# A change to a kernel

A Trainium2 kernel in Tile. Each change is traced through the code before it is run; then its result is given, and at the end why.

## The inputs

From the reference program:

~~~python
D_MODEL = 1024
BATCH = 1
SEQ = 512
DEPTH = 1
ROPE_THETA = 500000.0
EPS = 1e-6
Q_BLOCK = 128
D_FF = 2816
MLA_HEADS = 8
MLA_Q_RANK = 256
MLA_KV_RANK = 128
MLA_NOPE = 64
MLA_ROPE = 32
MLA_V = 64
MLA_WIDTH = MLA_HEADS * MLA_V
DIFF_HEADS = 4
DIFF_HEAD_DIM = 64
DIFF_ROT = DIFF_HEAD_DIM // 4
DIFF_WIDTH = DIFF_HEADS * 2 * DIFF_HEAD_DIM
IN_SPLITS = (MLA_Q_RANK, MLA_KV_RANK, MLA_ROPE, DIFF_WIDTH, DIFF_WIDTH, DIFF_WIDTH, D_MODEL, D_MODEL)
IN_COLS = sum(IN_SPLITS)
kernel_name = "hybrid_mla_diffattn_gated_macaron"
_first_inputs = setup_inputs
_narrow_inputs = setup_inputs
~~~

The reference program's inputs, by name, type and shape:

~~~text
x: float32 [1, 512, 1024]
positions: int32 [1, 512]
ffn1_norm: float32 [1, 1024]
ffn1_w_gate: float32 [1, 1024, 2816]
ffn1_w_up: float32 [1, 1024, 2816]
ffn1_w_down: float32 [1, 2816, 1024]
mix_norm: float32 [1, 1024]
w_in: float32 [1, 1024, 4000]
mla_q_norm: float32 [1, 256]
mla_w_uq: float32 [1, 256, 768]
mla_kv_norm: float32 [1, 128]
mla_w_ukv: float32 [1, 128, 1024]
diff_lam_q1: float32 [1, 64]
diff_lam_k1: float32 [1, 64]
diff_lam_q2: float32 [1, 64]
diff_lam_k2: float32 [1, 64]
diff_subln: float32 [1, 128]
w_proj_mla: float32 [1, 512, 1024]
w_proj_diff: float32 [1, 512, 1024]
w_out: float32 [1, 1024, 1024]
ffn2_norm: float32 [1, 1024]
ffn2_w_gate: float32 [1, 1024, 2816]
ffn2_w_up: float32 [1, 1024, 2816]
ffn2_w_down: float32 [1, 2816, 1024]
final_norm: float32 [1024]
~~~

## The kernel

This version passes the check below. Parts that the changes do not touch are left out, as marked.

~~~python
import math
from contextlib import ExitStack
import concourse.bass as bass
import concourse.tile as tile
from concourse import mybir
from concourse._compat import with_exitstack
F32 = mybir.dt.float32
F32R = mybir.dt.float32r
I32 = mybir.dt.int32
AF = mybir.ActivationFunctionType
ALU = mybir.AluOpType
AX = mybir.AxisListType
P = 128
T = 512
NB = T // P
DM = 1024
KT = DM // P
FF = 2816
FT = FF // P
EPS = 1e-6
NH = 8
NOPE = 64
ROPE = 32
VD = 64
DH = 4
HD = 64
ROT = 16
MLA_SCALE = (NOPE + ROPE) ** -0.5
DIFF_SCALE = HD ** -0.5
LAM_INIT = 0.8 - 0.6 * math.exp(-0.3 * 0)
TWO_PI = 2.0 * math.pi
C1 = 6.28125
C2 = TWO_PI - C1
PI_LO = 3.1415925
MAGIC = 12582912.0
RSQRT_MAGIC = float(0x5F3759DF)
BIG = 1e30
BF16 = mybir.dt.bfloat16
EN = mybir.EngineType
WARM = 8
CUT = 448
MLA_LAG = 3
MLA_FILL = (2, 2, 3, 3)
DIFF_FILL = (2, 3, 3, 4)
def as_f32(ap):
    return ap.bitcast(F32)
@with_exitstack
def hybrid_layer_kernel(ctx: ExitStack, tc: tile.TileContext, x, positions,
# ... lines 49 to 54 left out
    nc = tc.nc
    vec, act, pool, pe = nc.vector, nc.scalar, nc.gpsimd, nc.tensor
    const = ctx.enter_context(tc.tile_pool(name="const", bufs=1))
    small = ctx.enter_context(tc.tile_pool(name="small", bufs=4))
    wraw = ctx.enter_context(tc.tile_pool(name="wraw", bufs=1))
    wspl = ctx.enter_context(tc.tile_pool(name="wspl", bufs=3))
    psum = ctx.enter_context(tc.tile_pool(name="psum", bufs=2, space=bass.MemoryType.PSUM))
    BANKS = dict(gb=2, sc=3, tp=2, pv=1)
    def bank(tag="gb"):
        return psum.tile([P, T], F32, name="bank_" + tag, tag=tag, bufs=BANKS[tag])
    ident = const.tile([P, P], F32, name="ident")
    pool.memset(ident, 1.0)
    pool.affine_select(out=ident, in_=ident, compare_op=ALU.is_equal, fill=0.0, base=0,
                       pattern=[[-1, P]], channel_multiplier=1)
    ones = const.tile([P, 1], F32, name="ones")
    pool.memset(ones, 1.0)
    RAW = 2 * KT * 2 * P
    raws = [wraw.tile([P, RAW], F32, name="raw")]
    turns = [0, 0]
    def space(a, b):
        n = 0 if len(raws) > 1 else 1
        j, turns[n] = turns[n], 1 - turns[n]
        flat = raws[0][:, j * RAW // 2:j * RAW // 2 + a * b] if n else raws[j][:, 0:a * b]
        return flat.rearrange("p (a b) -> p a b", a=a)
    def load(view, eng=None):
        _, a, b = view.shape
        t = space(a, b)
        (eng or nc.sync).dma_start(out=t, in_=view)
        return t
    def split(src, eng=None):
        shape = list(src.shape)
        hi = wspl.tile(shape, F32R, name="whi", tag="whi")
        lo = wspl.tile(shape, F32R, name="wlo", tag="wlo")
        act.copy(hi, src)
        (eng or vec).tensor_tensor(out=lo, in0=src, in1=as_f32(hi), op=ALU.subtract)
        return hi, lo
    def kview(w, c0, c1):
        return w[0].rearrange("(a p) n -> p a n", p=P)[:, :, c0:c1]
    def mm3(ps, wh, wl, xh, xl, start, stop):
        pe.matmul(ps, wl, xh, start=start, stop=False)
        pe.matmul(ps, wh, xh, start=False, stop=False)
        pe.matmul(ps, wh, xl, start=False, stop=stop)
    def gemm(ps, whl, sel, xs):
        wh, wl = whl
        n = len(xs)
        for k, (xh, xl) in enumerate(xs):
            mm3(ps, sel(wh, k), sel(wl, k), xh, xl, k == 0, k == n - 1)
    def gemm_steps(ps, whl, sel, xs):
        wh, wl = whl
        n = len(xs)
        for k, (xh, xl) in enumerate(xs):
            mm3(ps, sel(wh, k), sel(wl, k), xh, xl, k == 0, k == n - 1)
            if k < n - 1:
                yield
    def kcols(w, k):
        return w[:, k, :]
# ... lines 111 to 114 left out
    def load_gains(where, group, eng):
        rows = sum(n for _, _, n in group)
        grow = where.tile([rows, P], F32, name="grow", tag=f"grow{rows}")
        r0 = 0
        for ap, name, n in group:
            eng.dma_start(out=grow[r0:r0 + n, :], in_=ap.rearrange("o (a p) -> (o a) p", p=P))
            r0 += n
        return grow
    def turn_gains(group, grow):
        rows = grow.shape[0]
        gc = const.tile([P, rows], F32, name="gc", tag=f"gc{rows}")
        ps = bank("pv")
        pe.transpose(ps[:, 0:rows], grow, ident[0:rows, 0:rows])
        vec.tensor_copy(gc, ps[:, 0:rows])
        r0 = 0
        for _, name, n in group:
            gains[name] = gc[:, r0:r0 + n]
            r0 += n
    def gain(name, k):
        return gains[name][:, k:k + 1]
    def rsqrt_cols(ssq, inv_n, n, name):
        v = small.tile([P, n], F32, name="rs_v")
        vec.tensor_scalar(out=v, in0=ssq, scalar1=inv_n, scalar2=EPS, op0=ALU.mult, op1=ALU.add)
        i = small.tile([P, n], I32, name="rs_i")
        vec.tensor_scalar(out=i, in0=v.bitcast(I32), scalar1=1, scalar2=None, op0=ALU.logical_shift_right)
        y = small.tile([P, n], F32, name=name, tag="rs_y")
        vec.tensor_scalar(out=y.bitcast(I32), in0=i, scalar1=-1.0, scalar2=RSQRT_MAGIC,
                          op0=ALU.mult, op1=ALU.add)
        h = small.tile([P, n], F32, name="rs_h")
        vec.tensor_scalar(out=h, in0=v, scalar1=-0.5, scalar2=None, op0=ALU.mult)
        for _ in range(3):
            t = small.tile([P, n], F32, name="rs_t")
# ... lines 147 to 150 left out
    def bcast_cols(r):
        ps = bank("sc")
        for tb in range(NB):
            pe.matmul(ps[:, tb * P:(tb + 1) * P], r[:, tb:tb + 1].broadcast_to([P, P]), ident,
                      start=True, stop=True)
        return ps
    def ssq_cols(sq):
        ps = bank("sc")
        for tb in range(NB):
            pe.matmul(ps[:, tb:tb + 1], sq[:, tb * P:(tb + 1) * P], ones, start=True, stop=True)
        return ps[:, 0:NB]
    Rb = const.tile([P, T], F32, name="Rb")
    dram = ctx.enter_context(tc.tile_pool(name="dram", bufs=1, space=bass.MemoryType.DRAM))
    x1d = dram.tile([KT, P, T], F32, name="x1d")
    xg_stack = ExitStack()
    xgp = xg_stack.enter_context(tc.tile_pool(name="xgp", bufs=1))
    ffn1_stack = ExitStack()
    xpool = ffn1_stack.enter_context(tc.tile_pool(name="xpool", bufs=1))
    xt = xpool.tile([P, KT, T], F32, name="xt")
    def new_x():
        return [[xgp.tile([P, KT // 2, T], F32R, name=f"x{part}{i}") for part in "hl"] for i in range(2)]
    def x_parts(X):
        return [(X[k % 2][0][:, k // 2, :], X[k % 2][1][:, k // 2, :]) for k in range(KT)]
    def gain_split(X, k, src, gain):
        xh, xl = (t[:, k // 2, :] for t in X[k % 2])
        act.activation(xh, src, AF.Copy, scale=gain)
        vec.scalar_tensor_tensor(out=xl, in0=src, scalar=gain, in1=as_f32(xh), op0=ALU.mult, op1=ALU.subtract)
    def set_R(r):
        ps = bcast_cols(r)
        vec.tensor_copy(Rb, ps)
    def ffn_pools(stack):
        names = (("work", 1), ("tt", 1), ("sums", 2))
        return [stack.enter_context(tc.tile_pool(name=n, bufs=b)) for n, b in names]
    raws.append(ffn1_stack.enter_context(tc.tile_pool(name="fraw", bufs=1)).tile([P, RAW], F32, name="fraw"))
    ffn1_pools = ffn_pools(ffn1_stack)
    with tc.tile_pool(name="xnat", bufs=1) as xnp:
        xn = xnp.tile([P, NB, DM], F32, name="xn")
        xv = x[0].rearrange("(b p) d -> p b d", p=P)
        grow1 = load_gains(xnp, gain_groups[0], act)
        grow2 = load_gains(xnp, gain_groups[1], pool)
        early = []
        for c in range(4):
            cs = slice(c * 256, (c + 1) * 256)
            nc.sync.dma_start(out=xn[:, :, cs], in_=xv[:, :, cs])
            if c == 0:
                early.append(load(kview(ffn1_w_gate, 0, P)))
        early.append(load(kview(ffn1_w_up, 0, P)))
        warm = xnp.tile([P, T], BF16, name="warm")
        vec.memset(warm, 0.0)
        with tc.manual_schedule(engines={EN.PE, EN.Activation, EN.DVE}):
            ps_first = [bank(), bank()]
            first_w = [[xnp.tile([P, KT, P], F32R, name=f"first_{n}{j}") for n in ("hi", "lo")] for j in range(2)]
            X = new_x()
            xg = x_parts(X)
            tps = {}
            def turn(*ks):
                for k in ks:
                    ps = tps[k] = bank(("sc", "tp", "sc", "tp", "sc", "pv", "sc", "tp")[k])
                    for tb in range(NB):
                        pe.transpose(ps[:, tb * P:(tb + 1) * P], xn[:, tb, k * P:(k + 1) * P], ident)
            def first_gemm(j, *ks):
                wh, wl = first_w[j]
                for k in ks:
                    mm3(ps_first[j], wh[:, k, :], wl[:, k, :], xg[k][0], xg[k][1], k == 0, k == KT - 1)
            def split_x(*ks):
                for k in ks:
                    gain_split(X, k, tps[k], gain("ffn1", k))
            def split_w(j, halves=(0, 1)):
                wh, wl = first_w[j]
                for h in halves:
                    ks = slice(4 * h, 4 * h + 4)
                    act.copy(wh[:, ks, :], early[j][:, ks, :])
                    vec.tensor_tensor(out=wl[:, ks, :], in0=early[j][:, ks, :], in1=as_f32(wh[:, ks, :]),
                                      op=ALU.subtract)
            def keep_x(*ks):
                for k in ks:
                    act.copy(xt[:, k, :], tps[k])
            for _ in range(WARM):
                pe.matmul(ps_first[1], warm[:, 0:P], warm, start=True, stop=True)
            turn(0, 1)
            turn_gains(gain_groups[0], grow1)
# ... lines 232 to 250 left out
            ssq = small.tile([P, NB], F32, name="ssq0")
            for tb in range(NB):
                junk = xnp.tile([P, DM], F32, name="junk", tag=f"junk{tb % 2}")
# ... lines 254 to 260 left out
        subg = const.tile([P, 1], F32, name="subg")
        vec.tensor_scalar(out=subg, in0=gain("sub", 0), scalar1=1.0 - LAM_INIT, scalar2=None, op0=ALU.mult)
    def sumsq_add(work, acc, k, src):
        if k == 0:
            vec.tensor_tensor(out=acc, in0=src, in1=src, op=ALU.mult)
        else:
            sq = work.tile([P, T], F32, name="sq", tag="w", bufs=6)
            act.activation(sq, src, AF.Square)
            vec.tensor_tensor(out=acc, in0=acc, in1=sq, op=ALU.add)
    HT = T // 2
    EIGHT = ("gb", "sc", "tp", "gb", "sc", "tp", "sc", "pv")
    turn8 = iter(lambda n=[0]: EIGHT[(n.__setitem__(0, n[0] + 1) or n[0] - 1) % 8], None)
    def bank8():
        return bank(next(turn8))
    def halves(ps):
        return ps.rearrange("p (g t) -> p g t", g=2)
    def hidden(work, hp, G):
        hh = hp.tile([P, 4, HT], F32R, name="hh")
        hl = hp.tile([P, 4, HT], F32R, name="hl")
        act.copy(hh, G)
        vec.tensor_tensor(out=hl, in0=G, in1=as_f32(hh), op=ALU.subtract)
        return hh, hl
    def plain_finish(work, G, s, ps_g, ps_u):
        g = work.tile([P, T], F32, name="g", tag="w", bufs=6)
        u = work.tile([P, T], F32, name="u", tag="w", bufs=6)
        vec.tensor_tensor(out=g, in0=ps_g, in1=Rb, op=ALU.mult)
        act.activation(g, g, AF.Silu)
        vec.tensor_tensor(out=u, in0=ps_u, in1=Rb, op=ALU.mult)
        vec.scalar_tensor_tensor(out=G[:, 2 * s:2 * s + 2, :].rearrange("p a t -> p (a t)"), in0=g, scalar=0.5,
                                 in1=u, op0=ALU.mult, op1=ALU.mult)
    def new_G(work):
        return work.tile([P, 4, HT], F32, name="G")
    class Operands:
        def __init__(self, ttp, sums, X, xhat):
            B = [[xhat[:, i::2, j * HT:(j + 1) * HT] for j in range(2)] for i in range(2)]
            new = lambda nm: [ttp.tile([P, KT // 2, HT], F32R, name=f"{nm}{part}") for part in "hl"]
            place = lambda i, j: [t[:, :, j * HT:(j + 1) * HT] for t in X[i]]
            self.t = {"B11": place(0, 0), "T1": place(0, 1), "B21": place(1, 0), "B22": place(1, 1),
                      "T2": new("t2"), "T3": new("t3"), "T4": new("t4")}
            self.B, self.sums = B, sums
        def put(self, name, src):
            hi, lo = self.t[name]
            act.copy(hi, src)
            vec.tensor_tensor(out=lo, in0=src, in1=as_f32(hi), op=ALU.subtract)
        def early(self):
            B, new = self.B, lambda nm: self.sums.tile([P, KT // 2, HT], F32, name=nm, tag="S")
            t3 = new("sum_t3")
            vec.tensor_tensor(out=t3, in0=B[1][1], in1=B[0][1], op=ALU.subtract)
            vec.tensor_tensor(out=B[0][1], in0=B[0][1], in1=B[0][0], op=ALU.subtract)
            self.put("T3", t3)
            t2 = new("sum_t2")
            vec.tensor_tensor(out=t2, in0=B[1][1], in1=B[0][1], op=ALU.subtract)
            self.put("T2", t2)
            t4 = new("sum_t4")
            vec.tensor_tensor(out=t4, in0=B[1][0], in1=t2, op=ALU.subtract)
            self.put("T4", t4)
        def late(self):
            for name, (i, j) in (("B11", (0, 0)), ("T1", (0, 1)), ("B21", (1, 0)), ("B22", (1, 1))):
                self.put(name, self.B[i][j])
    def strassen_pair(work, sums, ops, raw, G):
        A = [[raw[:, :, j::2, (1 - i) * P:(2 - i) * P] for j in range(2)] for i in range(2)]
        shape = [P, 2, KT // 2, P]
        def new(nm):
            return sums.tile(shape, F32, name=nm, tag="S")
        def product(ps, w, t, first):
            (wh, wl), (th, tl) = w, ops.t[t]
            for g in range(2):
                o = ps[:, g * HT:(g + 1) * HT]
                for k in range(KT // 2):
                    n = g == 0 and k == 0
                    last = g == 1 and k == KT // 2 - 1
                    pe.matmul(o, wl[:, g, k, :], th[:, k, :], start=first and n, stop=False, skip_group_check=True)
                    pe.matmul(o, wh[:, g, k, :], th[:, k, :], start=False, stop=False, skip_group_check=True)
                    pe.matmul(o, wh[:, g, k, :], tl[:, k, :], start=False, stop=last, skip_group_check=True)
        def keep(ps, nm):
            t = work.tile([P, T], F32, name=nm, tag="w", bufs=6)
            act.copy(t, ps)
            return t
        C = work.tile([P, 3, T], F32, name="C")
        a = bank8()
        product(a, split(A[0][0]), "B11", True)
        p1 = keep(a, "p1")
        s1 = new("s1")
# ... lines 344 to 346 left out
        c = bank8()
        product(c, split(s1), "T1", True)
        p5 = keep(c, "p5")
        product(a, split(s2), "T2", False)
        u2 = keep(a, "u2")
        b = bank8()
        product(b, split(A[0][1]), "B21", True)
        vec.tensor_tensor(out=C[:, 1, :], in0=b, in1=p1, op=ALU.add)
        vec.tensor_tensor(out=A[1][0], in0=A[0][0], in1=A[1][0], op=ALU.subtract)
        product(a, split(A[1][0]), "T3", False)
        u3 = keep(a, "u3")
        vec.tensor_tensor(out=C[:, 0, :], in0=u3, in1=p5, op=ALU.add)
        vec.tensor_tensor(out=A[0][0], in0=A[0][1], in1=s2, op=ALU.subtract)
        product(c, split(A[0][0]), "B22", False)
        vec.tensor_tensor(out=C[:, 2, :], in0=c, in1=u2, op=ALU.add)
        product(a, split(A[1][1]), "T4", False)
        av = halves(a)
        act.activation(G[:, 1:4, :], C[:, :, 0:HT], AF.Silu)
# ... lines 365 to 369 left out
    def load_pair(w_gate, w_up, m):
        raw = space(2 * KT, 2 * P).rearrange("p (g k) c -> p g k c", g=2)
        for g, w in enumerate((w_gate, w_up)):
            nc.sync.dma_start(out=raw[:, g], in_=kview(w, 2 * m * P, (2 * m + 2) * P))
        return raw
    NPAIR = FT // 2
    PLAIN = 2
    def ffn_up(pools, hp, w_gate, w_up, X, xsrc, xhat, gname, r, first, extra, down):
# ... lines 378 to 381 left out
        for m in range(PLAIN):
            G = new_G(work)
# ... lines 384 to 414 left out
        for m in range(PLAIN, NPAIR):
            if extra is not None:
                extra(m)
            G = new_G(work)
# ... lines 419 to 423 left out
    rc = const.tile([P, 20], F32, name="rc")
    pool.dma_start(out=rc, in_=rope_const)
    tabd = [dram.tile([P, T], F32, name=f"tabd{j}") for j in range(5)]
    wk1, ttp1, sums1 = ffn1_pools
    def rope_table(m):
# ... lines 429 to 432 left out
        pos = wk1.tile([P, T], I32, name="pos", tag="w", bufs=6)
        pool.dma_start(out=pos, in_=positions[0].partition_broadcast(P))
        a = wk1.tile([P, T], F32, name="ang", tag="w", bufs=6)
        kk = wk1.tile([P, T], F32, name="kk", tag="w", bufs=6)
# ... lines 437 to 446 left out
        vec.tensor_scalar(out=kk, in0=kk, scalar1=c[:, 2:3], scalar2=c[:, 3:4], op0=ALU.mult, op1=ALU.add)
        pool.dma_start(out=tabd[j], in_=kk)
    def hview(h, s):
        return [t[:, 2 * s:2 * s + 2, :].rearrange("p a t -> p (a t)") for t in h]
    wd1 = ffn1_w_down[0].rearrange("(a p) n -> p a n", p=P)
    def down1(pairs, each=None):
# ... lines 453 to 455 left out
        for n2 in range(KT // 2):
            pss = [bank8(), bank8()]
            ns = slice(n2 * 256, (n2 + 1) * 256)
            if each:
                raw = fraw[:, n2 % 2 * RAW // 2:][:, 0:nf * 256].rearrange("p (a b) -> p a b", a=nf)
# ... lines 461 to 463 left out
            for c0 in range(0, nf, 4):
                c1 = min(c0 + 4, nf)
                wh, wl = split(raw[:, c0:c1, :])
                for s in range(2):
                    cs = slice(s * P, (s + 1) * P)
                    for f in range(c0, c1):
                        mm3(pss[s], wh[:, f - c0, cs], wl[:, f - c0, cs], *hb[f], f == 0, f == nf - 1)
# ... lines 471 to 475 left out
    with tc.tile_pool(name="h1", bufs=3) as hp:
        with tc.tile_pool(name="xhat", bufs=1) as xhp:
            xhat = xhp.tile([P, KT, T], F32, name="xhat1")
            hs = ffn_up(ffn1_pools, hp, ffn1_w_gate, ffn1_w_up, X, xt, xhat, "ffn1", r0, ps_first, rope_table, down1)
        X = new_x()
        xg = x_parts(X)
        acc = wk1.tile([P, T], F32, name="acc", bufs=1)
        def after1(k):
            pool.dma_start(out=x1d[k], in_=xt[:, k, :])
            gain_split(X, k, xt[:, k, :], gain("mix", k))
            sumsq_add(wk1, acc, k, xt[:, k, :])
# ... lines 487 to 489 left out
    r1c = const.tile([P, NB], F32, name="r1c")
# ... lines 491 to 494 left out
    tcs = tbl.enter_context(tc.tile_pool(name="tcs", bufs=1, side="right"))
    tbl_a = ExitStack()
    tqk = tbl_a.enter_context(tc.tile_pool(name="tqk", bufs=1, side="right"))
    cmask = tcs.tile([P, T], F32, name="cmask")
    pool.memset(cmask, 0.0)
    pool.affine_select(out=cmask[:, T - P:T], in_=cmask[:, T - P:T], compare_op=ALU.is_ge, fill=-BIG,
                       base=0, pattern=[[-1, P]], channel_multiplier=1)
    tables = [(tqk if j < 3 else tcs).tile([P, T], F32, name=f"table{j}") for j in range(5)]
# ... lines 503 to 506 left out
    ymp = mix.enter_context(tc.tile_pool(name="ymp", bufs=NH // 2))
    ep = mix.enter_context(tc.tile_pool(name="ep", bufs=3))
    zp = mix.enter_context(tc.tile_pool(name="zp", bufs=2))
    qad = dram.tile([DH, 4, 64, T], F32, name="qad")
    kad = dram.tile([DH, 4, 64, T], F32, name="kad")
    kld = dram.tile([DH, P, T], F32, name="kld")
    gd_ = {nm: dram.tile([KT, P, T], F32, name=f"{nm}_d") for nm in ("gm", "gd")}
    dvd = dram.tile([P, DH, NB, 2, P], F32, name="dvd")
    mla = ExitStack()
    ml = mla.enter_context(tc.tile_pool(name="ml", bufs=1))
    lat = ExitStack()
    lt = lat.enter_context(tc.tile_pool(name="lt", bufs=1))
    tmp_stack = ExitStack()
    tp = tmp_stack.enter_context(tc.tile_pool(name="tp", bufs=1))
    def lat_norm(pss, gname, inv_n, name):
        hls = []
        sqa = ep.tile([P, T], F32, name="lsq", tag="e")
        for j, ps in enumerate(pss):
            z = ep.tile([P, T], F32, name="z", tag="e")
            vec.tensor_tensor(out=z, in0=ps, in1=Rb, op=ALU.mult)
            zh = lt.tile([P, T], F32R, name=f"{name}h{j}")
            zl = lt.tile([P, T], F32R, name=f"{name}l{j}")
# ... lines 529 to 547 left out
    wkr = tp.tile([P, KT, P], F32R, name="wkr")
# ... lines 549 to 555 left out
    for k in range(KT):
        pe.matmul(ps_k, wkr[:, k, :], xg[k][0], start=(k == 0), stop=False)
        pe.matmul(ps_k, wkr[:, k, :], xg[k][1], start=False, stop=(k == KT - 1))
    rq_ps = bcast_cols(rq)
    ckv, rkv = lat_norm([ps_ckv], "kv", 1.0 / 128, "ckv")
# ... lines 561 to 565 left out
    rep = tp.tile([P, P], F32, name="rep")
# ... lines 567 to 571 left out
    krt = tp.tile([P, T], F32, name="krt")
    vec.tensor_tensor(out=krt, in0=ps_k, in1=t_kr, op=ALU.mult)
    ps_kr = bank("sc")
    pe.matmul(ps_kr, rep, krt, start=True, stop=True)
    kt_h = [ml.tile([P, T], F32R, name=f"kth{o}") for o in range(2)]
    kt_l = [ml.tile([P, T], F32R, name=f"ktl{o}") for o in range(2)]
    for o in range(2):
        rows = slice(64, 128) if o == 0 else slice(0, 64)
        act.copy(kt_h[o][rows, :], ps_kr[rows, :])
        vec.tensor_tensor(out=kt_l[o][rows, :], in0=ps_kr[rows, :], in1=as_f32(kt_h[o][rows, :]), op=ALU.subtract)
    pss = [bank(t) for t in ("gb", "gb", "tp", "pv")]
    dvv = w_in[0].rearrange("(a p) n -> p a n", p=P)[:, :, off["dv"]:off["dv"] + 512]
    for k4 in range(2):
        raw = load(dvv[:, 4 * k4:4 * k4 + 4, :])
        for k2 in range(2):
            wh, wl = split(raw[:, 2 * k2:2 * k2 + 2, :])
            for kk in range(2):
                k = 4 * k4 + 2 * k2 + kk
                for tb in range(NB):
                    ts = slice(tb * P, (tb + 1) * P)
                    xh, xl = xg[k][0][:, ts], xg[k][1][:, ts]
                    pe.matmul(pss[tb], xh, wl[:, kk, :], start=(k == 0), stop=False)
                    pe.matmul(pss[tb], xh, wh[:, kk, :], start=False, stop=False)
                    pe.matmul(pss[tb], xl, wh[:, kk, :], start=False, stop=(k == KT - 1))
    rkvb = lt.tile([P, T], F32, name="rkvb")
    vec.tensor_copy(rkvb, bcast_cols(rkv))
    lamv = tp.tile([P, 4, HD], F32, name="lamv")
    for j, ap in enumerate((diff_lam_q1, diff_lam_k1, diff_lam_q2, diff_lam_k2)):
        pool.dma_start(out=lamv[:, j, :], in_=ap[0].partition_broadcast(P))
    nlam = const.tile([P, 1], F32, name="nlam")
    lsum = small.tile([P, 2], F32, name="lsum")
    for j in range(2):
        lj = small.tile([P, HD], F32, name="lj", bufs=1)
# ... lines 605 to 607 left out
    vec.tensor_tensor(out=nlam, in0=lsum[:, 0:1], in1=lsum[:, 1:2], op=ALU.subtract)
    vec.tensor_scalar(out=nlam, in0=nlam, scalar1=-1.0, scalar2=-LAM_INIT, op0=ALU.mult, op1=ALU.add)
    for tb in range(NB):
        vh = zp.tile([P, T], F32R, name="vh", tag="zh")
        vl = zp.tile([P, T], F32R, name="vl", tag="zl")
        act.activation(vh, pss[tb], AF.Copy, scale=r1c[:, tb:tb + 1])
        vec.scalar_tensor_tensor(out=vl, in0=pss[tb], scalar=r1c[:, tb:tb + 1], in1=as_f32(vh),
                                 op0=ALU.mult, op1=ALU.subtract)
        nc.sync.dma_start(out=dvd[:, :, tb, 0, :], in_=as_f32(vh).rearrange("p (h c) -> p h c", c=P))
        nc.sync.dma_start(out=dvd[:, :, tb, 1, :], in_=as_f32(vl).rearrange("p (h c) -> p h c", c=P))
    tmp_stack.close()
    rawq = space(2 * NH, NOPE + ROPE).rearrange("p (k h) c -> p k h c", k=2)
    nc.sync.dma_start(out=rawq, in_=mla_w_uq[0].rearrange("(a p) (h c) -> p a h c", p=P, c=NOPE + ROPE))
    uqh = [wspl.tile([P, NH, P], F32R, name="whi", tag="whi") for _ in range(2)]
    uql = [wspl.tile([P, NH, P], F32R, name="wlo", tag="wlo") for _ in range(2)]
    even = ((0, 0, 96), (96, 80, 96), (112, 64, 80))
    odd = ((64, 0, 64), (32, 64, 96), (0, 80, 96), (16, 64, 80))
    for a in range(2):
        for o, cs in ((0, even), (1, odd)):
            for d, s0, s1 in cs:
                dh = uqh[a][:, o::2, d:d + s1 - s0]
                src = rawq[:, a, o::2, s0:s1]
                act.copy(dh, src)
                vec.tensor_tensor(out=uql[a][:, o::2, d:d + s1 - s0], in0=src, in1=as_f32(dh), op=ALU.subtract)
    qf = []
    for h in range(NH):
        ps = bank(("gb", "sc")[h % 2])
        for a in range(2):
            mm3(ps, uqh[a][:, h, :], uql[a][:, h, :], cq[a][0], cq[a][1], a == 0, a == 1)
        q = ml.tile([P, T], F32, name=f"qf{h}")
        vec.tensor_tensor(out=q, in0=ps, in1=(t_even, t_odd)[h % 2], op=ALU.mult)
        qf.append(q)
    rawkv = space(NH, P)
    nc.sync.dma_start(out=rawkv, in_=mla_w_ukv[0].rearrange("p (h c) -> p h c", c=P))
    kvh = wspl.tile([P, 2, NH, NOPE], F32R, name="whi", tag="whi")
    kvl = wspl.tile([P, 2, NH, NOPE], F32R, name="wlo", tag="wlo")
    src = rawkv.rearrange("p h (g c) -> p g h c", g=2)
    act.copy(kvh, src)
    vec.tensor_tensor(out=kvl, in0=src, in1=as_f32(kvh), op=ALU.subtract)
    kf = []
    for pr in range(NH // 2):
        ps = bank(("gb", "sc")[pr % 2])
        sel = slice(2 * pr, 2 * pr + 2)
        mm3(ps, kvh[:, 0, sel, :].rearrange("p h c -> p (h c)"), kvl[:, 0, sel, :].rearrange("p h c -> p (h c)"),
            ch, cl, True, True)
        k = ml.tile([P, T], F32, name=f"kf{pr}")
        vec.tensor_tensor(out=k, in0=ps, in1=rkvb, op=ALU.mult)
        kf.append(k)
    vt = ml.tile([P, NB, NH // 2, 2, P], F32R, name="vt")
    for tb in range(NB):
        ps = bank(("tp", "tp", "pv", "gb")[tb])
        ts = slice(tb * P, (tb + 1) * P)
        pe.matmul(ps, ch[:, ts], kvl[:, 1], start=True, stop=False)
        pe.matmul(ps, ch[:, ts], kvh[:, 1], start=False, stop=False)
        pe.matmul(ps, cl[:, ts], kvh[:, 1], start=False, stop=True)
        pv = ps.rearrange("p (a o c) -> p a o c", o=2, c=VD)
        for o in range(2):
            hi = vt[:, tb, :, o, o * 64:o * 64 + 64]
            lo = vt[:, tb, :, o, 64 - o * 64:128 - o * 64]
            act.activation(hi, pv[:, :, o, :], AF.Copy, scale=rkv[:, tb:tb + 1])
            vec.scalar_tensor_tensor(out=lo, in0=pv[:, :, o, :], scalar=rkv[:, tb:tb + 1], in1=as_f32(hi),
                                     op0=ALU.mult, op1=ALU.subtract)
    lat.close()
    tbl_a.close()
    def softmax_block(ps, i, scale, nmax, den):
        n = (i + 1) * P
        e = ep.tile([P, T], F32, name="e", tag="e")
        vec.tensor_tensor_reduce(out=ps[:, 0:n], in0=ps[:, 0:n], in1=cmask[:, T - n:T], op0=ALU.add, op1=ALU.min,
                                 scale=-scale, scalar=3e38, accum_out=nmax)
        act.activation(e[:, 0:n], ps[:, 0:n], AF.Exp, bias=nmax, scale=-1.0, accum_out=den)
        return e
    def make_gates(nm, n2):
        raw = load(kview(w_in, off[nm] + n2 * 256, off[nm] + (n2 + 1) * 256))
        for s in range(2):
            yield
            ps = bank()
            yield from gemm_steps(ps, split(raw[:, :, s * P:(s + 1) * P], pool if nm == "gm" else vec), kcols, xg)
            g = zp.tile([P, T], F32, name="gate", tag="z")
            vec.tensor_tensor(out=g, in0=ps, in1=Rb, op=ALU.mult)
            act.activation(g, g, AF.Tanh, scale=0.5)
            nc.sync.dma_start(out=gd_[nm][n2 * 2 + s], in_=g)
    sws = [zp.tile([P, T], F32, name=f"sw{j}", bufs=1) for j in range(2)]
    for t in sws:
        pool.memset(t, 0.0)
    spilled = set()
    def diff_qk(h):
        for j, nm in enumerate(("dq", "dk")):
            yield
            raw = load(kview(w_in, off[nm] + h * P, off[nm] + (h + 1) * P))
            ps = bank()
            yield from gemm_steps(ps, split(raw), kcols, xg)
            zr = zp.tile([P, T], F32, name="zr", bufs=1)
            act.copy(zr, ps)
            sw = sws[j]
            for r in (0, 64):
                nc.sync.dma_start(out=sw[r:r + 8, :], in_=zr[r + 8:r + 16, :])
                nc.sync.dma_start(out=sw[r + 8:r + 16, :], in_=zr[r:r + 8, :])
            z = zp.tile([P, T], F32, name="z")
            vec.tensor_tensor(out=z, in0=ps, in1=t_cos, op=ALU.mult)
            vec.tensor_tensor(out=sw, in0=sw, in1=t_sin, op=ALU.mult)
            vec.tensor_tensor(out=z, in0=z, in1=sw, op=ALU.add)
            zh = zp.tile([P, T], F32R, name="zh", tag="zh")
            zl = zp.tile([P, T], F32R, name="zl", tag="zl")
            act.copy(zh, z)
            vec.tensor_tensor(out=zl, in0=z, in1=as_f32(zh), op=ALU.subtract)
            hi = [as_f32(zh[64 * u:64 * u + 64, :]) for u in range(2)]
            if nm == "dq":
                for u in range(2):
                    nc.sync.dma_start(out=qad[h, 3 * u], in_=hi[u])
                nc.sync.dma_start(out=qad[h, 1:3].rearrange("s r t -> (s r) t"), in_=as_f32(zl))
            else:
                for u in range(4):
                    nc.sync.dma_start(out=kad[h, u], in_=hi[u // 2])
                nc.sync.dma_start(out=kld[h], in_=as_f32(zl))
        spilled.add(h)
    jobs = [diff_qk(0), make_gates("gm", 0), diff_qk(1), make_gates("gm", 1), make_gates("gm", 2), make_gates("gm", 3)]
    stream = (u for job in jobs for u in job)
    def fill(n=1):
        for _ in range(n):
            if next(stream, "end") == "end":
                return
    ptp = mla.enter_context(tc.tile_pool(name="ptp", bufs=2))
    ym = []
    qhl, pts, yfs = {}, {}, {}
    def mla_prepare(h):
        pr, o = divmod(h, 2)
        rows = slice(o * 64, o * 64 + 64)
        act.copy(kt_h[o][rows, :], kf[pr][rows, :])
        vec.tensor_tensor(out=kt_l[o][rows, :], in0=kf[pr][rows, :], in1=as_f32(kt_h[o][rows, :]), op=ALU.subtract)
        qh = ptp.tile([P, T], F32R, name="qh", tag="qh")
        ql = ptp.tile([P, T], F32R, name="ql", tag="ql")
        act.copy(qh, qf[h])
        vec.tensor_tensor(out=ql, in0=qf[h], in1=as_f32(qh), op=ALU.subtract)
        qhl[h] = qh, ql
    def mla_scores(h, i):
        o = h % 2
        qh, ql = qhl[h]
        n = (i + 1) * P
        qs = slice(i * P, (i + 1) * P)
        ps = bank("sc")
        mm3(ps[:, 0:n], qh[:, qs], ql[:, qs], kt_h[o][:, 0:n], kt_l[o][:, 0:n], True, True)
        st = small.tile([P, 3], F32, name="st", tag="st", bufs=8)
        e = softmax_block(ps, i, MLA_SCALE, st[:, 0:1], st[:, 1:2])
        vec.reciprocal(st[:, 2:3], st[:, 1:2])
        vec.tensor_scalar(out=e[:, 0:n], in0=e[:, 0:n], scalar1=st[:, 2:3], scalar2=None, op0=ALU.mult)
        return e
    def mla_turn(h, i, e):
        if i == 0:
            pts[h] = [ptp.tile([P, 13, P], F32R, name=n, tag=n) for n in ("pth", "ptl")]
        pth, ptl = pts[h]
        ps = bank("tp")
        for j in range(i + 1):
            pe.transpose(ps[:, j * P:(j + 1) * P], e[:, j * P:(j + 1) * P], ident)
        pv = ps[:, 0:(i + 1) * P].rearrange("p (j c) -> p j c", c=P)
        blocks = slice(i, i + 3 * i + 1, 3)
        act.copy(pth[:, blocks, :], pv)
        vec.tensor_tensor(out=ptl[:, blocks, :], in0=pv, in1=as_f32(pth[:, blocks, :]), op=ALU.subtract)
    def mla_values(h):
        pr, o = divmod(h, 2)
        pth, ptl = pts.pop(h)
        if o == 0:
            yfs[pr] = ptp.tile([P, T], F32, name="yf", tag="yf", bufs=1)
        yf = yfs[pr]
        ps = bank("pv")
        for j in range(NB):
            qs = slice(j * P, T)
            ks = slice(4 * j, 3 * j + NB)
            pe.matmul(ps[:, qs], vt[:, j, pr, o, :], pth[:, ks, :], start=(j == 0), stop=False)
            pe.matmul(ps[:, qs], vt[:, j, pr, o, :], ptl[:, ks, :], start=False, stop=(j == NB - 1))
        hi, lo = slice(o * 64, o * 64 + 64), slice(64 - o * 64, 128 - o * 64)
        act.copy(yf[hi, :], ps[lo, :])
        vec.tensor_tensor(out=yf[hi, :], in0=ps[hi, :], in1=yf[hi, :], op=ALU.add)
        if o:
            yh = ymp.tile([P, T], F32R, name="ymh", tag="ymh")
            yl = ymp.tile([P, T], F32R, name="yml", tag="yml")
            act.copy(yh, yf)
            vec.tensor_tensor(out=yl, in0=yf, in1=as_f32(yh), op=ALU.subtract)
            ym.append((yh, yl))
    steps = [(h, i) for h in range(NH) for i in range(NB)]
    mla_prepare(0)
    es = {}
    for k in range(len(steps) + MLA_LAG + 2):
        if k < len(steps):
            h, i = steps[k]
            es[k] = mla_scores(h, i)
            if i == 1 and h + 1 < NH:
                mla_prepare(h + 1)
        b = k - MLA_LAG
        if 0 <= b < len(steps):
            mla_turn(*steps[b], es.pop(b))
        c = b - 1
        if c >= 0 and c % NB == NB - 1 and c < len(steps):
            mla_values(c // NB)
        fill(MLA_FILL[k % 4])
    mla.close()
    fill(1000)
    gp = mix.enter_context(tc.tile_pool(name="gp", bufs=1))
    df_stack = ExitStack()
    df = df_stack.enter_context(tc.tile_pool(name="df", bufs=2))
    yd = []
    jobs = [diff_qk(2), make_gates("gd", 0), diff_qk(3), make_gates("gd", 1), make_gates("gd", 2), make_gates("gd", 3)]
    stream = (u for job in jobs for u in job)
    heads = {}
    def diff_load(h):
        while h not in spilled:
            fill()
        qa = df.tile([P, 2, T], F32R, name="qa")
        ka = df.tile([P, 2, T], F32R, name="ka")
        kl = df.tile([P, T], F32R, name="kl")
        dv = df.tile([P, NB, 2 * P], F32R, name="dv")
        act.dma_start(out=as_f32(qa), in_=qad[h].rearrange("(s a) r t -> (a r) s t", s=2))
        act.dma_start(out=as_f32(ka), in_=kad[h].rearrange("(s a) r t -> (a r) s t", s=2))
        act.dma_start(out=as_f32(kl), in_=kld[h])
        act.dma_start(out=as_f32(dv), in_=dvd[:, h].rearrange("p b u c -> p b (u c)"))
        heads[h] = qa, ka, kl, dv, df.tile([P, NB, P], F32, name="o4"), small.tile([P, 8, NB], F32, name="hst", bufs=2)
    def diff_scores(h, i):
        qa, ka, kl, _, _, hst = heads[h]
        n = (i + 1) * P
        qs = slice(i * P, (i + 1) * P)
        es = []
        for s in range(2):
            rs = slice(s * 64, s * 64 + 64)
            ps = bank("sc")
            pe.matmul(ps[:, 0:n], qa[:, s, qs], ka[:, s, 0:n], start=True, stop=False)
            pe.matmul(ps[:, 0:n], qa[rs, s, qs], kl[rs, 0:n], start=False, stop=True)
            es.append(softmax_block(ps, i, DIFF_SCALE, hst[:, s, i:i + 1], hst[:, 2 + s, i:i + 1]))
            fill(DIFF_FILL[i])
        e1, e2 = es
        c = hst[:, 4, i:i + 1]
        vec.reciprocal(c, hst[:, 3, i:i + 1])
        vec.tensor_scalar(out=c, in0=c, scalar1=hst[:, 2, i:i + 1], scalar2=nlam, op0=ALU.mult, op1=ALU.mult)
        vec.scalar_tensor_tensor(out=e1[:, 0:n], in0=e2[:, 0:n], scalar=c, in1=e1[:, 0:n], op0=ALU.mult, op1=ALU.add)
        return e1
    def diff_turn(i, e):
        n = (i + 1) * P
        pt = [df.tile([P, T], F32R, name=f"pt{s}") for s in range(2)]
        ps = bank("tp")
        for j in range(i + 1):
            pe.transpose(ps[:, j * P:(j + 1) * P], e[:, j * P:(j + 1) * P], ident)
        act.copy(pt[0][:, 0:n], ps[:, 0:n])
        vec.tensor_tensor(out=pt[1][:, 0:n], in0=ps[:, 0:n], in1=as_f32(pt[0][:, 0:n]), op=ALU.subtract)
        return pt
    def diff_values(h, i, pt):
        _, _, _, dv, o4, hst = heads[h]
        ps = bank("pv")
        for j in range(i + 1):
            for s in range(2):
                pe.matmul(ps[:, 0:2 * P], pt[s][:, j * P:(j + 1) * P], dv[:, j, :],
                          start=(j == 0 and s == 0), stop=(j == i and s == 1))
        o = o4[:, i, :]
        act.copy(o, ps[:, P:2 * P])
        vec.tensor_tensor(out=o, in0=ps[:, 0:P], in1=o, op=ALU.add)
        osq = df.tile([P, P], F32, name="osq")
        act.activation(osq, o, AF.Square, accum_out=hst[:, 5, i:i + 1])
    def diff_finish(h):
        _, _, _, _, o4, hst = heads.pop(h)
        r1_ = hst[:, 6, :]
        vec.reciprocal(r1_, hst[:, 2, :])
        vec.tensor_tensor(out=hst[:, 7, :], in0=r1_, in1=r1_, op=ALU.mult)
        vec.tensor_tensor(out=hst[:, 7, :], in0=hst[:, 7, :], in1=hst[:, 5, :], op=ALU.mult)
        rn = rsqrt_cols(hst[:, 7, :], 1.0 / (2 * HD), NB, "r_o")
        vec.tensor_tensor(out=rn, in0=rn, in1=r1_, op=ALU.mult)
        for i in range(NB):
            vec.tensor_scalar(out=o4[:, i, :], in0=o4[:, i, :], scalar1=rn[:, i:i + 1], scalar2=None, op0=ALU.mult)
        return o4
    def diff_out(h, o4):
        yps = bank("tp")
        for i in range(NB):
            pe.transpose(yps[:, i * P:(i + 1) * P], o4[:, i, :], ident)
        yh = gp.tile([P, T], F32R, name=f"ydh{h}")
        yl = gp.tile([P, T], F32R, name=f"ydl{h}")
        act.activation(yh, yps, AF.Copy, scale=subg)
        vec.scalar_tensor_tensor(out=yl, in0=yps, scalar=subg, in1=as_f32(yh), op0=ALU.mult, op1=ALU.subtract)
        yd.append((yh, yl))
    diff_load(0)
    steps = [(h, i) for h in range(DH) for i in range(NB)]
    pend = {}
    for k in range(len(steps) + 7):
        if k < len(steps):
            h, i = steps[k]
            if i == 1 and h + 1 < DH:
                diff_load(h + 1)
            pend["e", k] = diff_scores(h, i)
        if 0 <= k - 1 < len(steps):
            pend["pt", k - 1] = diff_turn(steps[k - 1][1], pend.pop(("e", k - 1)))
        if 0 <= k - 2 < len(steps):
            diff_values(*steps[k - 2], pend.pop(("pt", k - 2)))
        h, i = divmod(k - 3, NB)
        if i == NB - 1 and 0 <= h < DH:
            pend["o", h] = diff_finish(h)
        h, i = divmod(k - 6, NB)
        if i == NB - 1 and 0 <= h < DH:
            diff_out(h, pend.pop(("o", h)))
    fill(1000)
    sums = [gp.tile([P, T], F32, name=f"sum{n}") for n in range(KT)]
    def project(wp, ys, nm, n2):
        raw = load(kview(wp, n2 * 256, (n2 + 1) * 256))
        for s in range(2):
            ps = bank()
            gemm(ps, split(raw[:, :, s * P:(s + 1) * P]), kcols, ys)
            n = n2 * 2 + s
            g = gp.tile([P, T], F32, name="gate", bufs=3)
            act.dma_start(out=g, in_=gd_[nm][n])
            if nm == "gm":
                vec.scalar_tensor_tensor(out=sums[n], in0=g, scalar=1.0, in1=ps, op0=ALU.add, op1=ALU.mult)
            else:
                vec.scalar_tensor_tensor(out=g, in0=g, scalar=1.0, in1=ps, op0=ALU.add, op1=ALU.mult)
                vec.tensor_tensor(out=sums[n], in0=sums[n], in1=g, op=ALU.add)
    for n2 in range(KT // 2):
        project(w_proj_mla, ym, "gm", n2)
    df_stack.close()
    tbl.close()
    mg = []
    mgs = ExitStack()
    x2p = ctx.enter_context(tc.tile_pool(name="x2p", bufs=1, side="right"))
    x2n = x2p.tile([P, NB, DM], F32, name="x2n")
    mgp = mgs.enter_context(tc.tile_pool(name="mgp", bufs=KT, side="right"))
    for n2 in range(KT // 2):
        project(w_proj_diff, yd, "gd", n2)
        for n in (2 * n2, 2 * n2 + 1):
            g = sums[n]
            mh = mgp.tile([P, T], F32R, name="mh")
            ml_ = mgp.tile([P, T], F32R, name="ml")
            act.copy(mh, g)
            vec.tensor_tensor(out=ml_, in0=g, in1=as_f32(mh), op=ALU.subtract)
            mg.append((mh, ml_))
    mix.close()
    fraw_stack = ExitStack()
    fraw2 = fraw_stack.enter_context(tc.tile_pool(name="fraw2", bufs=1)).tile([P, RAW], F32, name="fraw2")
    x2t = fraw_stack.enter_context(tc.tile_pool(name="x2tp", bufs=1)).tile([P, KT, T], F32, name="x2t")
    xr = mgs.enter_context(tc.tile_pool(name="xr", bufs=3))
    acc = xr.tile([P, T], F32, name="acc2", bufs=1)
    X = new_x()
    def turn_x2(k, xk):
        ps = bank("tp")
        for tb in range(NB):
            pe.transpose(ps[:, tb * P:(tb + 1) * P], xk[:, tb * P:(tb + 1) * P], ident)
        act.copy(x2n[:, :, k * P:(k + 1) * P], ps.rearrange("p (b c) -> p b c", c=P))
    last = None
    for n2 in range(KT // 2):
        raw = load(kview(w_out, n2 * 256, (n2 + 1) * 256))
        for s in range(2):
            k = n2 * 2 + s
            xk = x2t[:, k, :]
            act.dma_start(out=xk, in_=x1d[k])
            ps = bank()
            gemm(ps, split(raw[:, :, s * P:(s + 1) * P]), kcols, mg)
            if last:
                turn_x2(*last)
            vec.scalar_tensor_tensor(out=xk, in0=ps, scalar=0.5, in1=xk, op0=ALU.mult, op1=ALU.add)
            gain_split(X, k, xk, gain("ffn2", k))
            sumsq_add(xr, acc, k, xk)
            last = k, xk
    r2 = rsqrt_cols(ssq_cols(acc), 1.0 / DM, NB, "r2")
    turn_x2(*last)
    mgs.close()
    ffn2_stack = ExitStack()
    raws.append(fraw2)
    turns[0] = 1
    ffn2_pools = ffn_pools(ffn2_stack)
    hp2 = ctx.enter_context(tc.tile_pool(name="h2", bufs=3, side="right"))
    wd = ffn2_w_down[0].rearrange("(a p) n -> p a n", p=P)
    def hpart(h, tb, s):
        return [t[:, 2 * s + tb // 2, tb % 2 * P:(tb % 2 + 1) * P] for t in h]
    def mm3t(ps, h, wh, wl, first, last):
        pe.matmul(ps, h[0], wl, start=first, stop=False)
        pe.matmul(ps, h[0], wh, start=False, stop=False)
        pe.matmul(ps, h[1], wh, start=False, stop=last)
    def down2(pairs):
        f0, nf = 2 * pairs[0][0], 2 * len(pairs)
        raw = load(wd[:, f0:f0 + nf, :])
        for c in range(2):
            cs = slice(c * T, (c + 1) * T)
            pss = [bank8() for _ in range(NB)]
            for q, (_, h) in enumerate(pairs):
                wh, wl = split(raw[:, 2 * q:2 * q + 2, cs])
                for s in range(2):
                    for tb in range(NB):
                        mm3t(pss[tb], hpart(h, tb, s), wh[:, s, :], wl[:, s, :], q == s == 0, 2 * q + s == nf - 1)
            for tb in range(NB):
                vec.tensor_tensor(out=x2n[:, tb, cs], in0=x2n[:, tb, cs], in1=pss[tb], op=ALU.add)
    hs = ffn_up(ffn2_pools, hp2, ffn2_w_gate, ffn2_w_up, X, x2t, x2t, "ffn2", r2, None, None, down2)
    raws.pop()
    ffn2_stack.close()
    fraw_stack.close()
    xg_stack.close()
    fin = ctx.enter_context(tc.tile_pool(name="fin", bufs=1))
    gfin = fin.tile([P, DM], F32, name="gfin")
    pool.dma_start(out=gfin, in_=final_norm.partition_broadcast(P))
    pss = [[bank(a), bank(b)] for a, b in (("sc", "sc"), ("sc", "tp"), ("tp", "pv"), ("gb", "gb"))]
    def down(tb, f, wh, wl, c0, c1):
        m, s = divmod(f, 2)
        mm3t(pss[tb][c0 // T], hpart(hs[m], tb, s), wh[:, c0:c1], wl[:, c0:c1], f == FT - 6, f == FT - 1)
    NLAST = 4
    last = []
    for f2 in range(FT // 2 - 3, FT // 2):
        raw = load(wd[:, 2 * f2:2 * f2 + 2, :])
        for s in range(2):
            f = 2 * f2 + s
            if f < FT - NLAST:
                wh, wl = split(raw[:, s, :])
                for tb in range(NB):
                    down(tb, f, wh, wl, 0, T)
                    down(tb, f, wh, wl, T, DM)
            else:
                wh = fin.tile([P, DM], F32R, name=f"lwh{f}")
                wl = fin.tile([P, DM], F32R, name=f"lwl{f}")
                act.copy(wh, raw[:, s, :])
                vec.tensor_tensor(out=wl, in0=raw[:, s, :], in1=as_f32(wh), op=ALU.subtract)
                last.append((f, wh, wl))
    gx = fin.tile([P, DM], F32, name="gx")
    eps = fin.tile([P, 1], F32, name="eps")
    pool.memset(eps, EPS)
    for tb in range(NB):
        xo = x2n[:, tb, :]
        end = tb == NB - 1
        m0, m1, v, hv, sd, y, t = [fin.tile([P, 1], F32, name=f"fs{j}", bufs=2) for j in range(7)]
        for j, m in enumerate((m0, m1)):
            cs = slice(j * T, (j + 1) * T)
            for f, wh, wl in last:
                down(tb, f, wh, wl, j * T, (j + 1) * T)
            vec.tensor_tensor(out=xo[:, cs], in0=xo[:, cs], in1=pss[tb][j], op=ALU.add)
            junk = fin.tile([P, T], F32, name="junk", bufs=2)
            act.activation(junk, xo[:, cs], AF.Square, accum_out=m)
            if end:
                (pool if j else vec).tensor_tensor(out=gx[:, cs], in0=xo[:, cs], in1=gfin[:, cs], op=ALU.mult)
            if j == 0:
                act.activation(m0, m0, AF.Identity, scale=1.0 / DM, bias=eps)
# ... lines 1036 to 1040 left out
        vec.tensor_scalar(out=y, in0=t, scalar1=1.5, scalar2=y, op0=ALU.add, op1=ALU.mult)
        rows = slice(tb * P, (tb + 1) * P)
        if end:
            act.activation(xo[:, 0:CUT], gx[:, 0:CUT], AF.Copy, scale=y)
# ... lines 1045 to 1047 left out
        else:
            act.activation(xo, xo, AF.Copy, scale=y)
            pool.tensor_tensor(out=xo, in0=xo, in1=gfin, op=ALU.mult)
            nc.sync.dma_start(out=out[0, rows, :], in_=xo)
_INS = ['x', 'positions', 'ffn1_norm', 'ffn1_w_gate', 'ffn1_w_up', 'ffn1_w_down', 'mix_norm', 'w_in',
# ... lines 1053 to 1055 left out
_OUTS = [((1, T, DM), 'float32')]
def _rope_const():
    import numpy as np
    def freqs(rot):
        return np.power(5e5, -2.0 * np.arange(rot // 2) / rot)
# ... lines 1061 to 1081 left out
def kernel(**inputs):
# ... lines 1083 to 1085 left out
    from concourse.bass_utils import run_bass_kernel_spmd as _run
    nc = _bacc.Bacc("TRN2", target_bir_lowering=False, num_devices=1)
    arrays, args = {}, []
    feeds = [(n, _np.ascontiguousarray(inputs[n])) for n in _INS] + [("rope_const", _rope_const())]
    for name, a in feeds:
        arrays[f"in_{name}_dram"] = a
        args.append(nc.dram_tensor(f"in_{name}_dram", a.shape, mybir.dt.from_np(a.dtype), kind="ExternalInput").ap())
    for i, (shape, dtype) in enumerate(_OUTS):
        dt = mybir.dt.from_np(_np.dtype(dtype))
        args.append(nc.dram_tensor(f"out_{i}_dram", shape, dt, kind="ExternalOutput").ap())
# ... lines 1096 to 1100 left out
~~~

## The check

Each version is built for the chip and then run in the instruction-level simulator with its race detector on. The run must end, and the outputs must be finite and agree with the reference within bounds. A version can fail by a data race, a semaphore race, a deadlock, NaN or inf, wrong values, a read of memory that it has not written, or a refusal by the build. The simulator fills memory that was never written with NaN and refuses most reads of bytes that still belong to an earlier tile. Tile gives a tile its slot at its first write; tiles of one tag take their slots in the order in which the code first writes them, while other ready work may be reordered; a deadlock over slots is found when the kernel is built.

## Change 1, to the kernel above

~~~diff
--- before.py
+++ after.py
@@ -805,6 +805,10 @@
     df_stack = ExitStack()
     df = df_stack.enter_context(tc.tile_pool(name="df", bufs=2))
     yd = []
+    kls = [df.tile([P, 2, T], F32R, name=f"kl{j}", bufs=1) for j in range(2)]
+    for t in kls:
+        for s in range(2):
+            pool.memset(as_f32(t[64 - 64 * s:128 - 64 * s, s, :]), 0.0)
     jobs = [diff_qk(2), make_gates("gd", 0), diff_qk(3), make_gates("gd", 1), make_gates("gd", 2), make_gates("gd", 3)]
     stream = (u for job in jobs for u in job)
     heads = {}
@@ -813,11 +817,13 @@
             fill()
         qa = df.tile([P, 2, T], F32R, name="qa")
         ka = df.tile([P, 2, T], F32R, name="ka")
-        kl = df.tile([P, T], F32R, name="kl")
+        kl = kls[h % 2]
         dv = df.tile([P, NB, 2 * P], F32R, name="dv")
         act.dma_start(out=as_f32(qa), in_=qad[h].rearrange("(s a) r t -> (a r) s t", s=2))
         act.dma_start(out=as_f32(ka), in_=kad[h].rearrange("(s a) r t -> (a r) s t", s=2))
-        act.dma_start(out=as_f32(kl), in_=kld[h])
+        for s in range(2):
+            rs = slice(64 * s, 64 * s + 64)
+            act.dma_start(out=as_f32(kl[rs, s, :]), in_=kld[h, rs, :])
         act.dma_start(out=as_f32(dv), in_=dvd[:, h].rearrange("p b u c -> p b (u c)"))
         heads[h] = qa, ka, kl, dv, df.tile([P, NB, P], F32, name="o4"), small.tile([P, 8, NB], F32, name="hst", bufs=2)
     def diff_scores(h, i):
@@ -826,10 +832,9 @@
         qs = slice(i * P, (i + 1) * P)
         es = []
         for s in range(2):
-            rs = slice(s * 64, s * 64 + 64)
             ps = bank("sc")
             pe.matmul(ps[:, 0:n], qa[:, s, qs], ka[:, s, 0:n], start=True, stop=False)
-            pe.matmul(ps[:, 0:n], qa[rs, s, qs], kl[rs, 0:n], start=False, stop=True)
+            pe.matmul(ps[:, 0:n], qa[:, s, qs], kl[:, s, 0:n], start=False, stop=True)
             es.append(softmax_block(ps, i, DIFF_SCALE, hst[:, s, i:i + 1], hst[:, 2 + s, i:i + 1]))
             fill(DIFF_FILL[i])
         e1, e2 = es
~~~

### Trace

1. The diff, hunk by hunk.
- Hunk 1: two new tiles in pool `df`, names `kl0` and `kl1`, shape [128, 2, 512] F32R, `bufs=1`. Four `pool.memset` calls write 64-partition halves as F32.
- Hunk 2: `kl = kls[h % 2]` replaces a fresh [128, 512] tile with two slots. One load of `kld[h]` becomes two half loads on the Activation queue.
- Hunk 3: the second matmul of `diff_scores` contracts over 128 partitions with `qa[:, s, qs]` and `kl[:, s, 0:n]`. The name `rs` goes from that function. No PSUM tag or bank changes.

2. Which bytes of `kl` are written before the first read? The memset line is `t[64 - 64 * s:128 - 64 * s, s, :]`. For s=0 it covers partitions 64 to 127 of plane 0; for s=1, partitions 0 to 63 of plane 1. The load uses `rs = slice(64 * s, 64 * s + 64)` into `kl[rs, s, :]`: partitions 0 to 63 of plane 0, then 64 to 127 of plane 1. Each plane is 64 zeroed rows and 64 loaded rows over all 512 columns, with no gap and no overlap. `for t in kls` does this for both tiles, so heads 1 and 3 find their zeros as well as heads 0 and 2.

3. Does the product stay the same? `diff_qk` stores `qad[h, 0] = hi[0]`, `qad[h, 1:3]` = the two halves of `zl`, and `qad[h, 3] = hi[1]`. With `"(s a) r t -> (a r) s t"`, plane 0 of `qa` is hi0 on partitions 0 to 63 and lo0 on 64 to 127; plane 1 is lo1, then hi1. `ka` holds k-hi0 twice in plane 0 and k-hi1 twice in plane 1, so the first matmul gives hi·khi + lo·khi.

For s=0 the second matmul is now hi0·klo0 on the low rows plus lo0·0 on the high rows. For s=1 it is lo1·0 plus hi1·klo1. The old line took `qa[rs, s, qs]` with `kl[rs, 0:n]`, the same nonzero terms. The `qa` rows multiplied by zero are loaded, finite values, so no NaN enters by 0·NaN. `kld[h]` holds `zl` with sub-head 0 on rows 0 to 63, so `kld[h, rs, :]` picks the matching half. The values agree.

4. Shapes: i=0 gives n=128, stationary [128, 128], moving [128, 128]; i=2 gives n=384; i=3 gives n=512. The output is `ps[:, 0:n]`, at most 512 fp32, one bank. The start flag stays on the first matmul and stop on the second, into the same columns. Both are now full-array matmuls starting at partition 0, so the row position at partition 64 vanishes. The Trainium skill says matmuls start and complete in program order, so the accumulation into the bank keeps its order.

5. Do the persistent tiles lose the protection of rotating slots? Run the heads. `diff_load(0)` fills `kl0` before the loop. At k=1 (h=0, i=1), `diff_load(1)` fills `kl1`, which has no earlier reader. At k=5 (h=1, i=1), `diff_load(2)` rewrites `kl0`; its readers are the matmuls of k=0 to 3, already traced. At k=9, `diff_load(3)` rewrites `kl1` after the readers at k=4 to 7. At k=13 nothing is loaded, since h+1 = 4. Tile tracks write-after-read on the tile itself and emits the wait. The load for head 2 comes after head 0's last score and is read only from k=8. Zero halves are never rewritten, so they survive the reuse.

6. Can that wait close a cycle? The Activation queue must hold the head 2 load until head 0's second matmuls finish. Those need `qa`, `ka`, `kl0` and `sc` banks, all served by earlier instructions: the `sc` bank is released by the Exp of earlier scores. The old `kl` with two slots had head 2 wait on head 0 in the same way. `kl0` and `kl1` are allocated once and never wait for a slot of their own tag. The added load is one more Activation DMA with no consumer inside `diff_load`. Nothing waits backwards.

7. Do the memsets meet older owners of those bytes? `mla.close()` precedes `df`, and `fill(1000)` drains the old generators. The region may be that of `ml` or `ptp`; the tile release waits on all accessors, and the GpSimd write takes that wait. The matmul reads both the memset and DMA writes, so it carries waits on both. The zeros and the loads are disjoint rectangles, so their relative order is immaterial.

8. Space. `df` loses 2 × 2048 and gains 2 × 4096 bytes: +4 KiB. Before: qa 8, ka 8, kl 4, dv 8, o4 4, osq 1, pt0 and pt1 8 = 41 KiB; after, 45. `gp` holds ydh/ydl 16, sums 16, gate 6 = 38. Together 83 KiB.

The MLA stage, over the same lower pools, holds `ml` (kth/ktl 8, qf 16, kf 8, vt 16 = 48) and `ptp` (qh/ql 8, pth and ptl 2 × 2 × 6656 bytes = 26, yf 2 = 36): 84 KiB, or 86016 bytes. The new 83 KiB is 84992 bytes. `wraw`, `wspl`, `xgp`, `tcs`, `ymp`, `ep`, `zp`, `const` and `small` lie under both stages, and `lat` and `tqk` are closed before `ptp` opens. The stage that already fits is 1024 bytes larger than the changed one, so the limit is not crossed.

9. Operand legality. GpSimd writes only SBUF here, from partitions 0 and 64. `as_f32` makes both sides of each new DMA F32, so no cast is asked of the Activation queue; the Trainium skill reserves casting DMAs for GpSimd. Is an F32 memset under an F32R matmul accepted? `qa` and `ka` also receive their bytes through F32 views by DMA, but those writers are not compute instructions. Zero needs no rounding, so the value is safe; the Trainium skill does not say whether a builder tests the producer's dtype. This remains the residual doubt, with no line showing a refusal.

10. Names. `rs` was used only in the removed slice. The loop names `t` and `s` at kernel level collide with nothing printed that reads them later: `diff_load`, `diff_scores` and `make_gates` bind their own `s`, and `diff_qk` reads none. `df_stack.close()` comes after the loop over heads and `fill(1000)`, so no matmul reads `kls` after release.

11. Weighing: no fault was followed to failure. The riskiest new access is the matmul reading the zeroed half of `kl[:, s, 0:n]`; the memset over `t[64 - 64 * s:128 - 64 * s, s, :]` for both tiles closes it. The F32 producer of F32R data is the remaining uncertainty. The forecast is that the version passes.

Verdict before the run: it passes the check (chance of passing: 80 in 100).

### Result

The version passed the check. It also gave the right result on a Trainium2 chip.

## Why change 1 passed

A near version was refused by the build:

~~~text
AssertionError: memset: ap has dtype dt.float32r, which MEMSET cannot write (the compiler back end fails NEFF generation with NCC_IXCG864, an ISA check); memset a float32 bitcast of the access pattern instead, ap.bitcast(dt.float32), which fills it with the constant's float32 bits (a float32r matmul truncates the low 12 mantissa bits of whatever the tile holds)
  line 1102, in kernel: hybrid_layer_kernel(tc, *args)
  line 811, in hybrid_layer_kernel: pool.memset(t[64 - 64 * s:128 - 64 * s, s, :], 0.0)
~~~

From that version to this one:

~~~diff
--- before.py
+++ after.py
@@ -809,5 +809,5 @@
     for t in kls:
         for s in range(2):
-            pool.memset(t[64 - 64 * s:128 - 64 * s, s, :], 0.0)
+            pool.memset(as_f32(t[64 - 64 * s:128 - 64 * s, s, :]), 0.0)
     jobs = [diff_qk(2), make_gates("gd", 0), diff_qk(3), make_gates("gd", 1), make_gates("gd", 2), make_gates("gd", 3)]
     stream = (u for job in jobs for u in job)
~~~

The easiest place to break is the zeroing of the halves that the load leaves unwritten. The second matmul now contracts all 128 partitions of `kl[:, s, 0:n]`, while the loads fill only `kl[rs, s, :]`. The other 64 rows of each plane come from `pool.memset(as_f32(t[64 - 64 * s:128 - 64 * s, s, :]), 0.0)`, for both tiles and all 512 columns. Without them the matmul would read rows that nothing wrote in this tile, which hold the NaN fill or an earlier tile's data (not run). With them the extra products are zero, and the old terms, hi times `kl` per sub-head, remain.

The same line carries the dtype rule. The tiles are `F32R`, and the near version passed that access pattern straight to the memset. The build refused it: "ap has dtype dt.float32r, which MEMSET cannot write", naming `pool.memset(t[64 - 64 * s:128 - 64 * s, s, :], 0.0)`. The only difference is `as_f32`, which is `ap.bitcast(F32)`, the form that the message asks for. The rule comes from the message, not from a skill page. The truncation of low mantissa bits that the message mentions does not alter a zero.

Reuse is safe: head 2 reloads only the data halves of `kl0`, so the zeros stay.

The trace in hindsight. Step 2 decides the values: 64 zeroed and 64 loaded rows in each plane, for both tiles. Step 3's pairing and step 8's 83 KiB against 84 KiB recount correctly. Step 9 reached the right line but asked only whether an F32 writer under an F32R matmul is accepted; it did not say that a memset on the F32R pattern itself is refused, and it left its doubt to unknown builder behaviour. The pass settles that doubt: the build accepts the float32 bitcast, and the chip gave the right result.

To carry over. When a change zero-fills part of a float32r tile so that a matmul can read all its partitions, check that the memset covers every row the loads leave out and that it writes through a float32 bitcast.
